# A change to a kernel

A Trainium2 kernel in raw Bass. Each change is traced through the code before it is run; then its result is given, and at the end why.

## The inputs

From the reference program:

~~~python
D_MODEL = 1024
BATCH = 1
SEQ = 256
DEPTH = 2
HEAD_DIM = 64
ROPE_THETA = 500000.0
ROT_DIM = HEAD_DIM // 4
GRID_W = 64
EPS = 1e-6
NEG_INF = -1e30
QBLK = 128
A_HEADS = 3 * D_MODEL // (4 * HEAD_DIM)
A_WIDTH = A_HEADS * HEAD_DIM
A_PATTERNS = ((128, 1), (512, 4), (2048, 16))
B_GROUP_DIM = 64
B_GROUPS = D_MODEL // (4 * B_GROUP_DIM)
B_WIDTH = B_GROUPS * B_GROUP_DIM
B_CHUNK = 128
EVEN_IN = 3 * A_WIDTH + 2 * B_WIDTH
C_HEADS = D_MODEL // (2 * HEAD_DIM)
C_Q_RANK = D_MODEL // 4
C_KV_RANK = D_MODEL // 8
C_NOPE = HEAD_DIM
C_ROPE = HEAD_DIM // 2
C_V = HEAD_DIM
D_HEADS = D_MODEL // (2 * HEAD_DIM)
D_KV_HEADS = 2
D_GROUP = D_HEADS // D_KV_HEADS
D_THETA = 10000.0
ODD_IN = C_Q_RANK + C_KV_RANK + C_ROPE + (D_HEADS + 2 * D_KV_HEADS) * HEAD_DIM
N_EXPERTS = 16
EC_FACTOR = 2
EXPERT_FF = 512
N_Q_HEADS = 8
N_KV_HEADS = 2
GROUP = N_Q_HEADS // N_KV_HEADS
WINDOW = 128
ATTN_BLOCK = WINDOW
Q_WIDTH = N_Q_HEADS * HEAD_DIM
KV_WIDTH = N_KV_HEADS * HEAD_DIM
def setup_inputs(seed=0):
    out = dict(first_inputs(seed))
    for name, value in second_inputs(seed + 1).items():
        if name != "x":
            out[name + "_2"] = value
    return out
def setup_inputs(seed=0):
    import zlib
    import numpy as np
    out = dict(_drawn_inputs(seed))
    spreads = {}
    factors = {'even_gmlp_norm': 2.966,
     'even_b_spatial': 2.881,
     'odd_cq_norm': 8.0,
     'odd_ckv_norm': 8.0,
     'odd_dq_norm': 8.0,
     'odd_dk_norm': 8.0,
     'norm_ffn1_2': 4.677,
     'norm_mix_2': 3.495,
     'norm_ffn2_2': 5.541,
     'attn_sinks_2': 18.126,
     'conv_ln_g_2': 22.343,
     'conv_ln_b_2': 23.126,
     'gate_a_b_2': 51.319,
     'gate_x_b_2': 33.801,
     'norm_final_2': 22.141,
     'conv_b_b_2': 8.0,
     'lru_conv_b_2': 4.944,
     'rel_bias_2': 3.226}
    for name, (base, spread) in spreads.items():
        noise = np.random.default_rng([zlib.crc32(name.encode()), seed]).standard_normal(out[name].shape)
        drawn = base * np.exp(spread * noise) if base else spread * noise
        out[name] = jnp.asarray(drawn.astype(out[name].dtype))
    for name, factor in factors.items():
        out[name] = (out[name] * factor).astype(out[name].dtype)
    return out
~~~

## The kernel

This version passes the check below. Parts that the changes do not touch are left out, as marked.

~~~python
from contextlib import ExitStack
import concourse.bass as bass
import numpy as np
from concourse import mybir
F32 = mybir.dt.float32
F32R = mybir.dt.float32r
ACT = mybir.ActivationFunctionType
ALU = mybir.AluOpType
AX = mybir.AxisListType
P = 128
T = 256
NT = T // P
D = 1024
KD = D // P
# ... lines 15 to 21 left out
FT = FF // P
UNITS = 3 * FT
UNIT = SLOT // 4
NEAR = 64
# ... lines 26 to 47 left out
    at, out = 0, {}
# ... lines 49 to 55 left out
def build(nc, stream, ahead, params, consts, buckets, final_rows, x_in, out):
    ctx = ExitStack()
    with ctx:
        def sb(name, shape, dt=F32):
            return ctx.enter_context(nc.sbuf_tensor(name, shape, dt))
        def sem(name):
            return ctx.enter_context(nc.semaphore(name))
        ring = sb("ring", [P, RING, SLOT])
        x = sb("x", [P, NT, D])
        xn_base = nc.sbuf_base
        xn = sb("xn", [P, NT, D])
        hT_base = nc.sbuf_base
        hT = sb("hT", [P, KD, T])
        cat_base = nc.sbuf_base
        cat = sb("cat", [P, NT, D])
        cat_tail = sb("cat_tail", [P, SLOT // 2])
        par = sb("par", [P, NPARAM])
        con = sb("con", [P, NCONST])
        work_base = nc.sbuf_base
        work = sb("work", [P, 14848])
        stat = sb("stat", [P, 256])
        kept_base = nc.sbuf_base
        kept_slot = sb("kept_slot", [P, SLOT])
        bank = [ctx.enter_context(nc.psum_tensor(f"bank{i}", [P, 512], F32)) for i in range(8)]
        spread = nc.dram_tensor("spread", [8, SPAN], F32)
        def pc(name):
            return par[:, PCOL[name][0]:PCOL[name][1]]
        def cc(name):
            return con[:, CCOL[name][0]:CCOL[name][1]]
        ident, flip = cc("ident"), cc("flip")
        gains = pc("gains").rearrange("p (n k) -> p n k", k=KD)
        W = work
        def region(at, shape):
            n = int(np.prod(shape))
            ap = W[:, at:at + n]
            if len(shape) == 2:
                return ap.rearrange("p (a b) -> p a b", a=shape[0])
            if len(shape) == 3:
                return ap.rearrange("p (a b c) -> p a b c", a=shape[0], b=shape[1])
            return ap
        def part(name, base, at, shape):
# ... lines 97 to 104 stand in the diff
                     for b, (base, at) in enumerate(((kept_base, 0), (kept_base, 2 * UNIT), (work_base, 12352)))]
        rec_left = part("rec_left", work_base, 2048, [KD, T])
        TMP = 14848 - 3072
        PROBS = {"a": region(8704, (3, 2, NT * T)), "c": region(9728, (3, 2, NT * T)), "s": region(TMP, (3, 2, NT * T))}
        PROBS_T = {"a": region(11776, (2, 2 * NT * T)), "s": region(9728, (2, 2 * NT * T)), "c": cat}
        const_in = sem("const_in")
        params_in = sem("params_in")
        x_loaded = [sem("x0_loaded"), sem("x1_loaded")]
        first_in = [sem(f"first{u}_in") for u in range(3)]
        row_power_in = sem("row_power_in")
        slot_in = [sem(f"slot_in{i}") for i in range(RING)]
        slot_used = [sem(f"slot_used{i}") for i in range(RING)]
        x_ready = sem("x_ready")
        x_half = sem("x_half")
        x_part = sem("x_part")
        tail_done = sem("tail_done")
        scatter_part = sem("scatter_part")
        z_done = sem("z_done")
        sq_act, sq_dve = sem("sq_act"), sem("sq_dve")
        power_in = sem("power_in")
        power_out = sem("power_out")
        xn_done = [sem("xn0_done"), sem("xn1_done")]
        turned = sem("turned")
        turn_out = [sem("turn_out_act"), sem("turn_out_dve")]
        turn_src = sem("turn_src")
        proj_done = [sem("proj0_done"), sem("proj1_done")]
        proj_free = [sem("proj0_free"), sem("proj1_free")]
        dve_step = sem("dve_step")
        gelu_done = sem("gelu_done")
        gating_in = sem("gating_in")
        gating_done = sem("gating_done")
        scores_done = sem("scores_done")
        masked_done = sem("masked_done")
        squared = sem("squared")
        heads_out = sem("heads_out")
        probs_done = sem("probs_done")
        probs_turned = sem("probs_turned")
        probsT_done = sem("probsT_done")
        heads_done = sem("heads_done")
        norm_done = sem("norm_done")
        cat_hi, cat_low = sem("cat_hi"), sem("cat_low")
        route_pe, route_act, route_dve = sem("route_pe"), sem("route_act"), sem("route_dve")
        staged = sem("staged")
        ahead_in = [sem(f"ahead_in{i}") for i in range(AHEAD)]
        ahead_used = sem("ahead_used")
        gathered = sem("gathered")
        hcur_out = [sem("hcur_out_act"), sem("hcur_out_dve")]
        expert_gu = sem("expert_gu")
        expert_silu = sem("expert_silu")
        expert_act = sem("expert_act")
        expert_turned = sem("expert_turned")
        expert_actT = sem("expert_actT")
        y_out = [sem("y_out_act"), sem("y_out_dve")]
        scattered = sem("scattered")
        scatter_added = sem("scatter_added")
        turn_hi = sem("turn_hi")
        turn_lo = sem("turn_lo")
        hi_done = sem("hi_done")
        lo_done = sem("lo_done")
# ... lines 164 to 169 stand in the diff
        bucket_in = sem("bucket_in")
        spread_done = sem("spread_done")
        spread_ready = sem("spread_ready")
        spread_out = sem("spread_out")
        rows_in = sem("rows_in")
        rec_in, pad_clear = sem("rec_in"), sem("pad_clear")
        v_turned = sem("v_turned")
        v_out = sem("v_out")
        silu_done = sem("silu_done")
        tap_done = sem("tap_done")
        conv_done = sem("conv_done")
        conv_turned = sem("conv_turned")
        ln_done = sem("ln_done")
        rec_done = sem("rec_done")
        rec_gates = sem("rec_gates")
        rec_act = sem("rec_act")
        rec_dve = sem("rec_dve")
        rec_out = sem("rec_out")
        rec_hi, rec_lo = sem("rec_hi"), sem("rec_lo")
        final_in = sem("final_in")
        stored = sem("stored")
        def ge(eng, s, v):
            if v > 0:
                eng.wait_ge(s, v)
        def slot(n):
            return ring[:, n % RING, :]
        def loaded(eng, n):
            eng.wait_ge(slot_in[n % RING], 16 * (n // RING + 1))
        def used(eng, n):
            eng.wait_ge(slot_used[n % RING], n // RING + 1)
        def release(ins, n):
            ins.then_inc(slot_used[n % RING], 1)
        dve_steps = [0]
        def step(eng, ins):
            ins.then_inc(dve_step, 1)
            dve_steps[0] += 1
            eng.wait_ge(dve_step, dve_steps[0])
        def norm_groups(q):
# ... lines 208 to 244 left out
        uA = region(0, (NT, FF))
        A_Z, A_QK, A_V = 0, 512, 2048
        late = region(13824, (4, T))
# ... lines 248 to 250 left out
        uC = region(0, (NT, 1280))
        upq = region(2560, (NT, 768))
        kc = region(4096, (NT, C_HEADS, C_DIM))
        vC = region(13824, (NT, 512))
        qcT = region(5632, (C_HEADS, T))
        kcT = region(7680, (C_HEADS, T))
# ... lines 257 to 276 left out
        uS = region(0, (NT, 768))
        glu = region(1536, (4, T + KW - 1))
        gluf = W[:, 1536:1536 + 4 * (T + KW - 1)]
        gate_s = region(2680, (2, T))
        qkS = region(3192, (6, T))
        bias_s = region(4728, (S_HEADS, 2 * T))
        vS = region(2680, (NT, P))
        silu_s = region(1536, (4, T))
        conv_s = [cat[:, c // 2, 512 + (c % 2) * T:512 + (c % 2 + 1) * T] for c in range(4)]
        onehot = W[0:32, 8824:8824 + SPAN]
        off_mask = W[0:8, 9336:9336 + SPAN]
        spread_sb = W[0:8, 9848:9848 + SPAN]
        S1_GROUPS = pair_groups([(lambda t, b=b: uS[:, t, b * P:(b + 1) * P], P, qkS[:, b, :]) for b in range(4)]
                                + [(lambda t, b=b: dkkS[:, t, 2 * b:2 * b + 2, :].rearrange("p a b -> p (a b)"), P,
                                    qkS[:, 4 + b, :]) for b in range(2)], backward=(4,))
        gate_r = region(0, (KD, T))
        pad_r = region(2048, (KD, T + LW - 1))
        pad_rf = W[:, 2048:2048 + KD * (T + LW - 1)]
        rec = region(4120, (KD, T))
        dec = region(6168, (KD, T))
        inp = region(8216, (KD, T))
        tnh = region(10264, (KD, T))
        spare = pad_rf[:, 0:2048].rearrange("p (a b) -> p a b", a=KD)
        pick = region(8192, (NT, 512))
        pickg = region(9216, (NT, 512))
        putT = region(10240, (GRP, T))
        hcur = region(11264, (KD, P))
        pcur = region(12288, (T,))
        ybuf = region(12544, (D,))
        scan_a, scan_b, chosen, placed = (W[0:E, 12544 + T * i:12544 + T * (i + 1)] for i in range(4))
        ones = W[0:E, 13568:13568 + T]
        silu_e = region(13568, (2, P))
        act_e = region(13824, (2, P))
        actT_e = region(14080, (2, P))
        pick_g = region(14336, (NT, P))
        aff = region(14592, (NT, E))
        posT = region(14624, (NT, E))
        top8 = W[0:E, 14656:14664]
        ahead_buf = [region(0, (SLOT,)), region(SLOT, (SLOT,)),
                     nc.alloc_sbuf_tensor_at("ahead2", [P, SLOT], F32, offset=xn_base),
# ... lines 317 to 322 stand in the diff
                             ("n3", route_groups(3)), ("n4", norm_groups(4)), ("n5", norm_groups(5)),
                             ("s1", S1_GROUPS), ("cat_s", cat_groups(2)), ("n6", norm_groups(6)),
                             ("n7", norm_groups(7)), ("n8", norm_groups(8)), ("n9", norm_groups(9))):
            TURN_AT[name] = (len(TURNS), len(TURNS) + len(groups))
            TURNS += groups
        SPLIT_TURNS = ("n0", "cat_a", "n2", "n4", "cat_s", "n6", "n7", "n8", "n9")
        TURN_DONE, totals = [], {}
        for name, (first, end) in TURN_AT.items():
            for g in range(first, end):
                signal = turn_lo if name in SPLIT_TURNS else turn_out[g % 2]
                totals[signal.name] = totals.get(signal.name, 0) + 1
                TURN_DONE.append((signal, totals[signal.name]))
        def turn_pe(pe, name, lo=0, hi=None):
            first, end = TURN_AT[name]
            for g in range(first + lo, end if hi is None else first + hi):
                if g >= 4:
                    pe.wait_ge(*TURN_DONE[g - 4])
                for src, at, rows, cols in TURNS[g][0]:
                    out = bank[g % 4][0:rows, at:at + cols]
                    if name == "s1" and g == end - 1:
                        last = nc.tensor.matmul(out, src, flip, start=True, stop=True)
                    else:
                        last = nc.tensor.transpose(out, src, ident)
                last.then_inc(turned, 1)
        def turn_evac(eng, which, name, lo=0, hi=None):
            first, end = TURN_AT[name]
            for g in range(first + lo, end if hi is None else first + hi):
                if g % 2 != which:
                    continue
                eng.wait_ge(turned, g + 1)
                for dst, (rows, at, n), gain in TURNS[g][1]:
                    src = bank[g % 4][0:rows, at:at + n]
                    if which == 0:
                        last = nc.scalar.activation(dst, src, ACT.Copy, scale=1.0 if gain is None else gain)
                    elif gain is None:
                        last = nc.vector.tensor_copy(dst, src)
                    else:
                        last = nc.vector.tensor_scalar(dst, src, gain, None, ALU.mult)
                last.then_inc(turn_out[which], 1)
        CAT_FROM = {"cat_a": 3, "cat_s": 2}
        NEAR_TURNS = ("n4", "n6", "n7", "n8", "n9")
        def near(left, k):
            return left[:, KD - 1 - k, :]
        def split_evac(eng, which, name, j):
            g = TURN_AT[name][0] + j - CAT_FROM.get(name, 0)
            if which == 0:
# ... lines 369 to 372 left out
            for kk in range(2):
                k = 2 * j + kk
                src = bank[g % 4][:, kk * T:(kk + 1) * T]
                if name in NEAR_TURNS:
                    high, low = near(near_hi, k), near(near_lo, k)
                else:
                    high, low = hT_hi[:, k, :], left_lo[:, k, :]
                gain = None if name.startswith("cat") else gains[:, int(name[1:]), k:k + 1]
                if which == 0:
                    last = nc.scalar.activation(high, src, ACT.Copy, scale=1.0 if gain is None else gain)
                elif gain is None:
                    last = nc.vector.tensor_tensor(low, src, high.bitcast(F32), ALU.subtract)
                else:
                    last = nc.vector.scalar_tensor_tensor(low, src, gain, high.bitcast(F32), ALU.mult,
                                                          ALU.subtract)
            last.then_inc(turn_lo if which else turn_hi, 1)
# ... lines 389 to 392 left out
        def gate_unit(f):
            return max(3 * f - 1, 0)
        def up_unit(f):
            return max(3 * f, 1)
        def down_unit(f):
            return min(3 * f + 4, UNITS - 1)
        PASS = 8
        PASS_UNITS = 3 * PASS
# ... lines 401 to 407 left out
        UNIT_BASE, LOW_BASE = {}, {}
        for name in STAGE_UNITS:
            UNIT_BASE[name] = sum(STAGE_UNITS[i] for i in UNIT_BASE)
# ... lines 411 to 415 left out
        def high_buf(name, u):
            if name in ("r_in", "r_out"):
                return rec_units[(u + (16 if name == "r_out" else 0)) % 3][0][:, :]
            return unit_hi[:, (UNIT_BASE[name] + u) % SPLIT, :]
        def low_buf(name, u):
            if name in ("r_in", "r_out"):
                return rec_units[(u + (16 if name == "r_out" else 0)) % 3][1][:, :]
            return unit_lo[:, (UNIT_BASE[name] + u) % SPLIT, :]
        def split_high(act, name, u, it=0):
            n = START[name] + u // 4
            if name == "a_in" and u < 3:
                act.wait_ge(first_in[u], 16)
            elif u % 4 == 0 or (name == "a_in" and u == 3):
                act.wait_ge(slot_in[n % RING], 16 * (n // RING + 1) + 16 * it)
            if u >= depth(name) or name in FOLLOWS_UNITS or name == "r_out":
                act.wait_ge(unit_used, UNIT_BASE[name] + u - depth(name) + 1 + PASS_UNITS * it)
            nc.scalar.activation(high_buf(name, u), raw_unit(name, u), ACT.Copy).then_inc(hi_done, 1)
        def split_low(v, name, u, it=0):
            n = START[name] + u // 4
            v.wait_ge(hi_done, UNIT_BASE[name] + u + 1 + PASS_UNITS * it)
            low = nc.vector.tensor_tensor(low_buf(name, u), raw_unit(name, u), high_buf(name, u).bitcast(F32),
                                          ALU.subtract)
            low.then_inc(slot_used[n % RING] if slot_end(name, u) else lo_done, 1)
        def high_ready(pe, name, u, it=0):
            pe.wait_ge(hi_done, UNIT_BASE[name] + u + 1 + PASS_UNITS * it)
        def low_ready(pe, name, u, it=0):
# ... lines 442 to 444 left out
            else:
                pe.wait_ge(lo_done, LOW_BASE[name] + low_count(name, u) + (PASS_UNITS - RING) * it)
# ... lines 447 to 460 left out
        def up(n, tiles, first, base, stride, width, last):
            return (n, tiles, lambda k: slot(n)[:, base + k * stride:base + k * stride + width],
# ... lines 463 to 472 left out
        stage("c_up", [up(n, 2, 0, 0, 768, 512, False), up(n, 2, 0, 512, 768, 256, False),
                       up(n, 1, 2, 1536, 0, 512, False), up(n, 1, 2, 2048, 0, 512, True)])
# ... lines 475 to 505 left out
        def split_proj_pe(pe, name, after=None, rows_done=None):
# ... lines 507 to 509 left out
            for m in range(first, end):
# ... lines 511 to 514 left out
                if m in LAST_ADDS and name in TAILS and name != "r_out":
                    for t in range(NT):
                        for j in range(4):
                            u = 4 * (m - first) + j
                            high = high_buf(name, u).rearrange("p (k c) -> p k c", k=2)
                            low = low_buf(name, u).rearrange("p (k c) -> p k c", k=2)
                            high_ready(pe, name, u)
                            low_ready(pe, name, u)
                            for kk in range(2):
                                for left, right in ((left_hi, high), (left_lo, high), (left_hi, low)):
                                    mm = nc.tensor.matmul(proj_bank(m, t)[:, 0:width],
                                                          left[:, 2 * j + kk, t * P:(t + 1) * P], right[:, kk, 0:width],
                                                          start=(j == 0 and kk == 0 and right is high and left is left_hi),
                                                          stop=(j == 3 and kk == 1 and right is low),
                                                          skip_group_check=True)
                            if t == 1:
                                mm.then_inc(unit_used, 1)
# ... lines 532 to 536 left out
                for j in range(4):
                    u = 4 * (m - first) + j
                    high = high_buf(name, u).rearrange("p (k c) -> p k c", k=2)
                    low = low_buf(name, u).rearrange("p (k c) -> p k c", k=2)
# ... lines 541 to 543 left out
                    if name == "r_out" and u == 7:
                        low_ready(pe, name, u)
                        for t in range(NT):
                            for kk in range(2):
                                for left, right in ((left_hi, high), (left_lo, high), (left_hi, low)):
                                    mm = nc.tensor.matmul(proj_bank(m, t)[:, 0:width],
                                                          left[:, 2 * j + kk, t * P:(t + 1) * P], right[:, kk, 0:width],
                                                          start=False, stop=(kk == 1 and right is low), skip_group_check=True)
                            mm.then_inc(unit_used if t else tail_done, 1)
                        continue
                    for kk in range(2):
                        for t in range(NT):
                            for left in (left_hi, left_lo):
                                nc.tensor.matmul(proj_bank(m, t)[:, 0:width], left[:, 2 * j + kk, t * P:(t + 1) * P],
                                                 high[:, kk, 0:width], start=(j == 0 and kk == 0 and left is left_hi),
                                                 stop=False, skip_group_check=True)
                    low_ready(pe, name, u)
                    for kk in range(2):
                        for t in range(NT):
                            mm = nc.tensor.matmul(proj_bank(m, t)[:, 0:width], left_hi[:, 2 * j + kk, t * P:(t + 1) * P],
                                                  low[:, kk, 0:width], start=False, stop=(j == 3 and kk == 1),
                                                  skip_group_check=True)
                    mm.then_inc(unit_used, 1)
                    if after is not None:
                        after(m - first, j)
        def split_proj(eng, which, name, dst=None, midway=None, after=None, among=None, evac=None):
            first, end = PROJ_AT[name]
            part_of = split_low if which else split_high
            for j in range(4):
                if j == 2 and midway is not None:
                    midway()
                if j >= TURNED_FROM.get(SPLIT_PROJ[name], 0):
                    if evac is not None:
                        evac(eng, j)
                    elif name not in ("a_out", "s_out"):
                        split_evac(eng, which, SPLIT_PROJ[name], j)
                if j >= EARLY or name not in STAGE_AFTER.values():
                    part_of(eng, name, j)
            for m in range(first, end):
# ... lines 583 to 587 left out
                if dst is not None and dst(m - first) is not None:
                    proj_copy_one(eng, m, which, dst(m - first))
                if after is not None:
                    after(m - first)
        def proj_out(eng, m, t):
            if split_stage(m):
                name, c = split_stage(m)
                eng.wait_ge(unit_used, UNIT_BASE[name] + (6 + 2 * c if name == "s_out" else 4 * c + 4))
# ... lines 596 to 600 left out
        def proj_copy_one(eng, m, t, dst, scalar=None):
# ... lines 602 to 605 left out
            if t == 0 or scalar:
                nc.scalar.activation(dst, src, ACT.Copy).then_inc(proj_free[t], 1)
# ... lines 608 to 674 left out
        def norm_act(act, p, name):
            scratch, stage = W[:, 0:1024] if p == 10 else W[:, 13824:14848], STAGE_AFTER.get(name)
            if stage in EARLY_STAGES:
                for u in range(EARLY):
                    split_high(act, stage, u)
# ... lines 680 to 704 left out
            nc.scalar.activation(xn[:, 0, 0:512], x[:, 0, 0:512], ACT.Copy, scale=stat[:, RS:RS + 1]).then_inc(xn_done[0], 1)
            if late:
                act.wait_ge(*X_SOURCE[p])
                split_high(act, stage, 0)
            act.wait_ge(power_out, POWERS[name + "b"] + 1)
            nc.scalar.activation(xn[:, 1, 512:1024], x[:, 1, 512:1024], ACT.Copy,
                                 scale=stat[:, RS + 1:RS + 2]).then_inc(xn_done[0], 1)
            if late:
                split_high(act, stage, 1)
        SCALED = {q: 2 * i for i, q in enumerate((0, 2, 4, 5, 6, 7, 8, 9))}
        def xn_act(act, at, src=None):
            for half in range(2):
                cols = slice(512 * half, 512 * half + 512)
                nc.scalar.activation(xn[:, 0, cols], (x[:, 0, :] if src is None else src)[:, cols], ACT.Copy,
                                     scale=stat[:, at:at + 1]).then_inc(xn_done[0], 1)
        def xn_dve(v, at, src=None):
# ... lines 721 to 786 left out
        def double_norm_act(act):
# ... lines 788 to 801 left out
            split_high(act, "ffn0", 0)
            act.wait_ge(power_out, POWERS["f0"] + 1)
            xn_act(act, ZR + 2, zs[0])
            split_high(act, "ffn0", 1)
# ... lines 806 to 902 left out
        def weigh_pe(pe, name, i):
            g, heads = PAIR_AT[name] + i, HEADS[name][2 * i:2 * i + 2]
            ge(pe, cat_low, g - 1)
            for s in range(NT):
                for hh in range(2):
# ... lines 908 to 910 left out
                    mm = nc.tensor.matmul(bank[2 + g % 2][64 * hh:64 * hh + 64, 0:T], heads[hh][2](s),
                                          PROBS_T[name][:, g % 2, at:at + T], start=(s == 0), stop=(s == NT - 1),
                                          skip_group_check=True)
# ... lines 914 to 945 left out
        def probsT_act(act, name, i):
            g = PAIR_AT[name] + i
            ge(act, heads_done, g - 1)
            for hh in range(2):
                act.wait_ge(probs_turned, 2 * g + hh + 1)
                nc.scalar.activation(PROBS_T[name][:, g % 2, hh * 512:(hh + 1) * 512], bank[hh][:, :],
                                     ACT.Copy).then_inc(probsT_done, 1)
        def heads_hi_act(act, name, i):
            g = PAIR_AT[name] + i
            act.wait_ge(heads_done, g + 1)
            nc.scalar.activation(hT_hi[:, i, :], bank[2 + g % 2][:, 0:T], ACT.Copy).then_inc(cat_hi, 1)
# ... lines 957 to 1223 left out
        def c_mix_act(act):
            def squares(c):
                n = 512 if c == 1 else P
                for t in range(NT):
# ... lines 1228 to 1230 left out
                    if c == 2:
                        last = nc.scalar.activation(uC[:, t, 1152:1280], src[:, P:2 * P], ACT.Copy)
# ... lines 1233 to 1291 left out
        def moe_pe(pe, l, n0):
# ... lines 1293 to 1324 left out
            def group(g, first):
                seen = 4 * l + g
                later = 0 if first else 32 * (g - 1)
                for e in range(GRP):
# ... lines 1329 to 1341 left out
                    for half, n in enumerate((na, nb)):
# ... lines 1343 to 1345 left out
                        for kk in range(4):
                            for j in range(4):
                                mm = nc.tensor.matmul(bank[4 + e % 2][32 * j:32 * j + 32, 0:256],
# ... lines 1349 to 1351 left out
                                                      skip_group_check=True)
# ... lines 1353 to 1363 left out
                    for j in range(4):
                        for i in range(4):
                            mm = nc.tensor.matmul(bank[7][32 * i:32 * i + 32, 0:256],
                                                  actT_e[:, e % 2, j * CAP:(j + 1) * CAP],
                                                  w[:, j, i * 256:(i + 1) * 256], start=(j == 0), stop=(j == 3),
                                                  skip_group_check=True)
# ... lines 1370 to 1379 left out
                for i in range(4):
                    t, half = reversed(divmod(i, 2)) if l else divmod(i, 2)
                    mm = nc.tensor.matmul(bank[2 * t + half][:, :], pcur[:, t * P:(t + 1) * P],
                                          ybuf[:, half * 512:(half + 1) * 512], start=first, stop=True,
                                          skip_group_check=True)
# ... lines 1385 to 1390 left out
        def hcur_act(act, l, q, g=0):
            act.wait_ge(gathered, 8 * l + 1 + 2 * g)
            for k in range(4):
                last = nc.scalar.activation(hcur[:, k, :], bank[4][:, k * P:(k + 1) * P], ACT.Copy,
                                            scale=gains[:, q, k:k + 1])
            last.then_inc(hcur_out[0], 1)
        def moe_act(act, l, n0):
# ... lines 1398 to 1405 left out
            def others():
                act.wait_ge(route_pe, s + 4)
                nc.scalar.activation(pcur, bank[0][:, 0:T], ACT.Copy)
                nc.scalar.activation(putT[:, 1, :], bank[0][:, T:2 * T], ACT.Copy).then_inc(route_act, 1)
            def group(g, first):
                seen = 4 * l + g
                for e in range(GRP):
                    nd = moe_slots(n0, e, first)[2]
                    act.wait_ge(expert_gu, 4 * seen + e + 1)
                    nc.scalar.activation(silu_e[:, e % 2, :], bank[4 + e % 2][:, 0:P], ACT.Silu).then_inc(expert_silu, 1)
# ... lines 1416 to 1421 left out
                    for i in range(2):
                        last = nc.scalar.activation(ybuf[32 * e:32 * e + 32, i * 256:(i + 1) * 256],
                                                    bank[7][32 * i:32 * i + 32, 0:256], ACT.Copy)
# ... lines 1425 to 1427 left out
                    if first and e == 2 and l == 1:
                        act.dma_start(W[:, 0:D], bass.AP(tensor=final_rows.tensor, offset=0, ap=[[0, P], [1, D]]))\
# ... lines 1430 to 1497 left out
                    nc.vector.tensor_tensor(act_e[:, e % 2, :], silu_e[:, e % 2, :], bank[4 + e % 2][:, P:2 * P],
                                            ALU.mult).then_inc(expert_act, 1)
                    v.wait_ge(expert_turned, 4 * seen + e + 1)
                    nc.vector.tensor_copy(actT_e[:, e % 2, :], bank[6][:, 0:P]).then_inc(expert_actT, 1)
                    if e == 0:
                        v.wait_ge(scattered, seen + 1)
                    if nd is None:
                        v.wait_ge(ahead_used, AHEAD * l + HELD.index((e, 2)) + 1)
                    else:
                        v.wait_ge(slot_used[nd % RING], nd // RING + 1 + (0 if first else 2 * (g - 1)))
                    for i in range(2, 4):
                        last = nc.vector.tensor_copy(ybuf[32 * e:32 * e + 32, i * 256:(i + 1) * 256],
                                                     bank[7][32 * i:32 * i + 32, 0:256])
                    last.then_inc(y_out[1], 1)
                    if first and e == 1:
                        others()
            group(0, True)
            with v.Fori(1, E // GRP) as g:
                hcur_dve(v, l, q, g)
                group(g, False)
            for i in range(4):
                t, cols = HALVES[i] if l else ROWS[i]
                if i == 3:
                    v.wait_ge(scattered, 4 * l + 5)
                else:
                    v.wait_ge(scatter_part, 12 * l + 10 + i)
                xs = x[:, t, cols]
                nc.vector.tensor_tensor(xs, bank[2 * t + cols.start // 512][:, :], xs,
                                        ALU.add).then_inc(scatter_added if i == 3 else x_part, 1)
                if l == 1:
                    weighted_part(v, i)
        def moe_pool(pool, l):
            pool.wait_ge(route_act, 2 * l + 2)
            pool.wait_ge(route_dve, 6 * l + 6)
            with pool.Fori(1, E // GRP) as g:
                pool.wait_ge(scattered, 4 * l + g + 1)
                for t in range(NT):
                    nc.gpsimd.tensor_copy(pick_g[:, t, :], W[:, bass.ds(g * P + 8192 + 512 * t, P)])
# ... lines 1536 to 1563 stand in the diff
                high_ready(pe, name, u, it)
                pe.wait_ge(ffn_act, base + f + 1 + PASS * it)
                if f == FT - 1:
                    low_ready(pe, name, u, it)
                    for i in range(4):
                        t, half = divmod(i, 2)
                        for left, right in ((act_hi, high), (act_lo, high), (act_hi, low)):
                            mm = nc.tensor.matmul(bank[2 * t + half][:, :], left[:, f % 2, t * P:(t + 1) * P],
                                                  right[:, half * 512:(half + 1) * 512], start=False,
                                                  stop=(right is low), skip_group_check=True)
                        mm.then_inc(unit_used if i == 3 else tail_done, 1)
                    return
                for j in range(4):
                    t, half = j // 2, j % 2
                    for left in (act_hi, act_lo):
                        nc.tensor.matmul(bank[j][:, :], left[:, f % 2, t * P:(t + 1) * P],
                                         high[:, half * 512:(half + 1) * 512],
                                         start=(f == 0 and left is act_hi), stop=False, skip_group_check=True)
                low_ready(pe, name, u, it)
                for j in range(4):
                    t, half = j // 2, j % 2
                    mm = nc.tensor.matmul(bank[j][:, :], act_hi[:, f % 2, t * P:(t + 1) * P],
                                          low[:, half * 512:(half + 1) * 512], start=False,
                                          stop=False, skip_group_check=True)
                mm.then_inc(unit_used, 1)
            gate_up(0)
            gate_up(1)
            down(0)
            with pe.Fori(0, 2) as it:
                for f in range(2, 2 + PASS):
                    gate_up(f, it)
                    down(f - 1, it)
            for f in range(2 + 2 * PASS, FT):
                gate_up(f)
                down(f - 1)
            down(FT - 1)
        def ffn_act_engine(act, i):
            base, name = FT * i, f"ffn{i}"
            def tile(f, it=0):
# ... lines 1603 to 1613 stand in the diff
            tile(1)
            with act.Fori(0, 2) as it:
                for f in range(2, 2 + PASS):
                    tile(f, it)
            for f in range(2 + 2 * PASS, FT):
                tile(f)
        def ffn_dve(v, i):
            base, name = FT * i, f"ffn{i}"
            def tile(f, it=0):
# ... lines 1623 to 1633 stand in the diff
                nc.vector.tensor_tensor(act_lo[:, f % 2, :], act_f[:, f % 2, :], act_hi[:, f % 2, :].bitcast(F32),
                                        ALU.subtract).then_inc(ffn_act, 1)
            for j in range(4):
                split_evac(v, 1, FFN_TURNS[name], j)
            tile(0)
            tile(1)
            with v.Fori(0, 2) as it:
                for f in range(2, 2 + PASS):
                    tile(f, it)
            for f in range(2 + 2 * PASS, FT):
                tile(f)
            if NEXT_FFN.get(name):
                ahead_low(v, NEXT_FFN[name])
            if name == "ffn0":
                v.wait_ge(x_ready, 3)
            for i in range(4):
                t, cols = ROWS[i]
                if i == 3:
                    v.wait_ge(unit_used, UNIT_BASE[name] + UNITS)
                else:
                    v.wait_ge(tail_done, TAIL_AT[name] + i)
                xs = x[:, t, cols]
                nc.vector.scalar_tensor_tensor(xs, bank[i][:, :], 0.5, xs, ALU.mult,
                                               ALU.add).then_inc(x_ready if i == 3 else x_part, 1)
        conv_bank = [bank[0], bank[1]]
        convw = pc("convw").rearrange("p (c j) -> p c j", c=4)
        OPS = [(c, j) for c in range(4) for j in range(KW + 1)]
        odd_s = kept_slot[:, 0:4 * T].rearrange("p (c t) -> p c t", c=4)
        def s_mix_pe(pe):
            n0 = START["s_in"]
            places = [(n0, 0, P), (n0, 2 * P, 3 * P), (n0 + 1, 0, P), (n0 + 1, 2 * P, 3 * P)]
            for c, (n, av, ag) in enumerate(places):
                if c % 2 == 0:
                    loaded(pe, n)
                w = slot(n).rearrange("p (k c) -> p k c", k=KD)
                for at, col in ((0, av), (T, ag)):
                    for k in range(KD):
                        if c == 0 and at == 0 and k % 2 == 0:
# ... lines 1672 to 1701 left out
            for u, (c, j) in enumerate(MIXED_UNITS):
                high = high_buf("s_out", u).rearrange("p (k c) -> p k c", k=2)
                low = low_buf("s_out", u).rearrange("p (k c) -> p k c", k=2)
# ... lines 1705 to 1713 left out
                if (c, j) == MIXED_UNITS[-1]:
                    low_ready(pe, "s_out", u)
                    for t in range(NT):
                        for kk in range(2):
                            for left, right in ((hT_hi, high), (cat_lo, high), (hT_hi, low)):
                                mm = nc.tensor.matmul(proj_bank(first + c, t)[:, :], left[:, 2 * j + kk, t * P:(t + 1) * P],
                                                      right[:, kk, :], start=False, stop=(kk == 1 and right is low),
                                                      skip_group_check=True)
                        mm.then_inc(unit_used if t else tail_done, 1)
                    break
                for kk in range(2):
                    for t in range(NT):
                        for left in (hT_hi, cat_lo):
                            nc.tensor.matmul(proj_bank(first + c, t)[:, :], left[:, 2 * j + kk, t * P:(t + 1) * P],
                                             high[:, kk, :], start=(j == 0 and kk == 0 and left is hT_hi), stop=False,
                                             skip_group_check=True)
                low_ready(pe, "s_out", u)
                for kk in range(2):
                    for t in range(NT):
                        mm = nc.tensor.matmul(proj_bank(first + c, t)[:, :], hT_hi[:, 2 * j + kk, t * P:(t + 1) * P],
                                              low[:, kk, :], start=False, stop=(j == 3 and kk == 1), skip_group_check=True)
                mm.then_inc(unit_used, 1)
        def s_mix_act(act):
# ... lines 1737 to 1749 left out
            for t in range(NT):
                src = bass.AP(tensor=spread, offset=1 + P * t, ap=[[1, P], [SPAN, S_HEADS], [1, T]])
# ... lines 1752 to 1758 left out
            nc.scalar.activation(vS[:, :, :].rearrange("p a b -> p (a b)"), bank[7][:, 0:T], ACT.Copy).then_inc(v_out, 1)
            turn_evac(act, 0, "s1")
            attend_act(act, "s")
            def conv_silu():
                for j in (2, 3):
                    g = TURN_AT["cat_s"][0] + j - 2
                    act.wait_ge(turned, g + 1)
                    for kk in range(2):
                        c = 2 * j - 4 + kk
                        last = nc.scalar.activation(silu_s[:, c, :], bank[g % 4][:, kk * T:(kk + 1) * T], ACT.Silu,
                                                    bias=pc("lnb")[:, c:c + 1], scale=pc("lng")[:, c:c + 1])
                    last.then_inc(silu_done, 1)
                for j in (2, 3):
                    act.wait_ge(silu_done, j - 1)
                    nc.scalar.activation(hT_hi[:, 2 * j:2 * j + 2, :], silu_s[:, 2 * j - 4:2 * j - 2, :],
                                         ACT.Copy).then_inc(turn_hi, 1)
            for u in range(4):
                split_high(act, "s_out", u)
            conv_silu()
            for u in range(4, 8):
                split_high(act, "s_out", u)
# ... lines 1780 to 1859 left out
        def r_mix_pe(pe):
            turns = TURN_AT["n8"][0]
            def halves(g):
                for i in range(2):
                    u, out = 2 * g + i, bank[(g + 4) % 8][:, i * T:(i + 1) * T]
                    high = high_buf("r_in", u).rearrange("p (k c) -> p k c", k=KD)
                    low = low_buf("r_in", u).rearrange("p (k c) -> p k c", k=KD)
                    high_ready(pe, "r_in", u)
                    for k in range(KD):
                        if u == 0 and k % 2 == 0:
                            pe.wait_ge(*TURN_DONE[turns + k // 2])
                        nc.tensor.matmul(out, high[:, k, :], near(near_hi, k), start=(k == 0), stop=False)
                        nc.tensor.matmul(out, high[:, k, :], near(near_lo, k), start=False, stop=False)
                    low_ready(pe, "r_in", u)
                    for k in range(KD):
                        mm = nc.tensor.matmul(out, low[:, k, :], near(near_hi, k), start=False, stop=(k == KD - 1))
                    mm.then_inc(unit_used, 1)
# ... lines 1877 to 1897 left out
        def r_mix_act(act):
            for j in range(4):
                split_evac(act, 0, "n8", j)
            split_high(act, "r_in", 2)
# ... lines 1902 to 1905 left out
            split_high(act, "r_in", 3)
            act.wait_ge(pad_clear, 1)
            for g in range(4):
                act.wait_ge(unit_used, UNIT_BASE["r_in"] + 2 * g + 2)
                nc.scalar.activation(pad_r[:, 2 * g:2 * g + 2, LW - 1:], bank[4 + g][:, :].rearrange("p (a b) -> p a b", a=2),
                                     ACT.Copy).then_inc(rec_in, 1)
                split_high(act, "r_in", 2 * g + 4)
                if g < 3:
                    split_high(act, "r_in", 2 * g + 5)
        def r_gelu_act(act, g):
            act.wait_ge(unit_used, UNIT_BASE["r_in"] + 2 * g + 10)
            nc.scalar.activation(gate_r[:, 2 * g:2 * g + 2, :].rearrange("p a b -> p (a b)"), bank[g][:, :],
                                 ACT.Gelu_apprx_tanh).then_inc(wide_act, 1)
        def r_gates_act(act):
# ... lines 1920 to 1929 left out
            split_high(act, "r_in", 11)
            act.wait_ge(rec_act, 11)
            nc.scalar.activation(dec, dec, ACT.Exp).then_inc(rec_act, 1)
            split_high(act, "r_in", 12)
            act.wait_ge(rec_act, 12)
            nc.scalar.activation(spare, dec, ACT.Square).then_inc(rec_act, 1)
            split_high(act, "r_in", 13)
            act.wait_ge(rec_dve, 4)
            nc.scalar.activation(tnh, tnh, ACT.Sqrt, scale=-1.0).then_inc(rec_act, 1)
            for u in (14, 15):
                split_high(act, "r_in", u)
            for g in range(3):
                r_gelu_act(act, g)
            for u in range(2):
                split_high(act, "r_out", u)
            r_gelu_act(act, 3)
            split_high(act, "r_out", 2)
            for j in range(4):
                act.wait_ge(rec_out, j + 1)
                nc.scalar.activation(rec_left[:, 2 * j:2 * j + 2, :], tnh[:, 2 * j:2 * j + 2, :], ACT.Copy).then_inc(rec_hi, 1)
            for u in range(3, 8):
                split_high(act, "r_out", u)
        def r_mix_dve(v):
# ... lines 1953 to 1975 left out
            base = len(OPS) - 1
            for g in range(4):
                split_low(v, "r_in", 2 * g + 3)
                v.wait_ge(rec_in, g + 1)
                for i in range(2 * LW):
# ... lines 1981 to 1985 left out
                    else:
                        v.wait_ge(tap_done, base + 2 * (LW - 1) * g + i - 1)
# ... lines 1988 to 2088 left out
        def _(act):
# ... lines 2090 to 2118 left out
            act.dma_start(W[:, 0:D], bass.AP(tensor=final_rows.tensor, offset=D, ap=[[0, P], [1, D]]))\
# ... lines 2120 to 2241 left out
        w, at = s[n].reshape(P, KD, 512), 0
# ... lines 2243 to 2320 left out
~~~

## The check

Each version is built for the chip and then run in the instruction-level simulator with its race detector on. The run must end, and the outputs must be finite and agree with the reference within bounds. A version can fail by a data race, a semaphore race, a deadlock, NaN or inf, wrong values, a read of memory that it has not written, or a refusal by the build. The simulator fills memory that was never written with NaN and refuses most reads of bytes that still belong to an earlier tile.

## Change 1, to the kernel above

~~~diff
--- before.py
+++ after.py
@@ -97,8 +97,8 @@
             return nc.alloc_sbuf_tensor_at(name, [P] + shape, F32R, offset=base + 4 * at)
         hT_hi = part("hT_hi", hT_base, 0, [KD, T])
         norm_lo, cat_lo = part("norm_lo", cat_base, 0, [KD, T]), part("cat_lo", xn_base, 0, [KD, T])
-        near_hi = nc.alloc_sbuf_tensor_at("near_hi", [P, KD, T], F32R, offset=hT_base - NEAR)
-        near_lo = nc.alloc_sbuf_tensor_at("near_lo", [P, KD, T], F32R, offset=cat_base - NEAR)
+        near_both = nc.alloc_sbuf_tensor_at("near_both", [P, 2, KD, T], F32R, offset=hT_base - NEAR)
+        near_hi, near_lo = near_both[:, 0, :, :], near_both[:, 1, :, :]
         act_hi, act_lo = part("act_hi", work_base, 3072, [2, T]), part("act_lo", work_base, 3584, [2, T])
         unit_hi, unit_lo = part("unit_hi", work_base, 5632, [SPLIT, UNIT]), part("unit_lo", work_base, 9728, [SPLIT, UNIT])
         rec_units = [[part(f"rec_unit{b}_{i}", base, at + i * UNIT, [UNIT]) for i in range(2)]
@@ -164,6 +164,8 @@
         unit_used = sem("unit_used")
         ffn_product = sem("ffn_product")
         ffn_silu = sem("ffn_silu")
+        ffn_half = sem("ffn_half")
+        ffn_sum = sem("ffn_sum")
         ffn_act = sem("ffn_act")
         wide_done = sem("wide_done")
         wide_act, wide_dve = sem("wide_act"), sem("wide_dve")
@@ -317,6 +319,7 @@
                      nc.alloc_sbuf_tensor_at("ahead3", [P, SLOT], F32, offset=cat_base), kept_slot]
         silu_f = region(2048, (2, T))
         act_f = region(2560, (2, T))
+        sum_f = region(5120, (2, T))
         TURNS, TURN_AT = [], {}
         for name, groups in (("n0", norm_groups(0)), ("a", A_GROUPS), ("cat_a", gated_group()), ("n1", route_groups(1)),
                              ("n2", norm_groups(2)), ("c1", C1_GROUPS), ("c2", C2_GROUPS), ("c3", C3_GROUPS),
@@ -1536,28 +1539,31 @@
                 nc.gpsimd.tensor_copy(pcur, W[:, bass.ds(g * T + 10240, T)]).then_inc(staged, 1)
         NEXT_FFN = {"ffn1": "ffn2", "ffn2": "r_in"}
         FFN_TURNS = {"ffn0": "n4", "ffn1": "n6", "ffn2": "n7", "ffn3": "n9"}
+        def hidden_bank(f, which):
+            return bank[4 + 2 * (f % 2) + which]
         def ffn_pe(pe, i):
             base, name = FT * i, f"ffn{i}"
             turns = TURN_AT[FFN_TURNS[name]][0]
-            def hidden(f, u, at, it):
-                out = bank[4 + f % 4][:, at:at + T]
+            def hidden(f, u, which, it):
+                out = hidden_bank(f, which)
                 high = high_buf(name, u).rearrange("p (k c) -> p k c", k=KD)
                 low = low_buf(name, u).rearrange("p (k c) -> p k c", k=KD)
                 high_ready(pe, name, u, it)
                 for k in range(KD):
                     if u == 0 and k % 2 == 0:
                         pe.wait_ge(*TURN_DONE[turns + k // 2])
-                    nc.tensor.matmul(out, high[:, k, :], near(near_hi, k), start=(k == 0), stop=False)
-                    nc.tensor.matmul(out, high[:, k, :], near(near_lo, k), start=False, stop=False)
+                    nc.tensor.matmul(out[:, :], high[:, k, :], near_both[:, :, KD - 1 - k, :], start=(k == 0), stop=False,
+                                     skip_group_check=True)
                 low_ready(pe, name, u, it)
                 for k in range(KD):
-                    mm = nc.tensor.matmul(out, low[:, k, :], near(near_hi, k), start=False, stop=(k == KD - 1))
+                    mm = nc.tensor.matmul(out[:, 0:T], low[:, k, :], near(near_hi, k), start=False, stop=(k == KD - 1),
+                                          skip_group_check=True)
                 mm.then_inc(unit_used, 1)
             def gate_up(f, it=0):
-                if f >= 4:
-                    pe.wait_ge(ffn_act, base + f - 3 + PASS * it)
+                if f >= 2:
+                    pe.wait_ge(ffn_act, base + f - 1 + PASS * it)
                 hidden(f, gate_unit(f), 0, it)
-                hidden(f, up_unit(f), T, it)
+                hidden(f, up_unit(f), 1, it)
             def down(f, it=0):
                 u = down_unit(f)
                 high, low = high_buf(name, u), low_buf(name, u)
@@ -1603,11 +1609,17 @@
                 if f + 1 < FT:
                     split_high(act, name, gate_unit(f + 1), it)
                     split_high(act, name, up_unit(f + 1), it)
-                split_high(act, name, down_unit(f), it)
-                act.wait_ge(unit_used, UNIT_BASE[name] + up_unit(f) + 1 + PASS_UNITS * it)
                 if f >= 2:
                     act.wait_ge(ffn_act, base + f - 1 + PASS * it)
-                nc.scalar.activation(silu_f[:, f % 2, :], bank[4 + f % 4][:, 0:T], ACT.Silu).then_inc(ffn_silu, 1)
+                def lower_half(which, u):
+                    act.wait_ge(unit_used, UNIT_BASE[name] + u + 1 + PASS_UNITS * it)
+                    nc.scalar.activation(sum_f[:, f % 2, :], hidden_bank(f, which)[:, T:2 * T], ACT.Copy).then_inc(ffn_half, 1)
+                lower_half(0, gate_unit(f))
+                split_high(act, name, down_unit(f), it)
+                act.wait_ge(ffn_sum, 2 * (base + f) + 1 + 2 * PASS * it)
+                nc.scalar.activation(silu_f[:, f % 2, :], sum_f[:, f % 2, :], ACT.Silu).then_inc(ffn_silu, 1)
+                act.wait_ge(ffn_silu, base + f + 1 + PASS * it)
+                lower_half(1, up_unit(f))
             for j in range(4):
                 split_evac(act, 0, FFN_TURNS[name], j)
             tile(0)
@@ -1623,11 +1635,18 @@
                 if f + 1 < FT:
                     split_low(v, name, gate_unit(f + 1), it)
                     split_low(v, name, up_unit(f + 1), it)
+                total = sum_f[:, f % 2, :]
+                def add_halves(which):
+                    v.wait_ge(ffn_half, 2 * (base + f) + 1 + which + 2 * PASS * it)
+                    nc.vector.tensor_tensor(total, hidden_bank(f, which)[:, 0:T], total, ALU.add).then_inc(ffn_sum, 1)
+                add_halves(0)
                 split_low(v, name, down_unit(f), it)
                 v.wait_ge(ffn_silu, base + f + 1 + PASS * it)
+                add_halves(1)
                 if f >= 2:
                     v.wait_ge(unit_used, UNIT_BASE[name] + down_unit(f - 2) + 1 + PASS_UNITS * it)
-                up = bank[4 + f % 4][:, T:2 * T]
+                v.wait_ge(ffn_sum, 2 * (base + f + 1) + 2 * PASS * it)
+                up = total
                 nc.vector.tensor_tensor(act_f[:, f % 2, :], silu_f[:, f % 2, :], up, ALU.mult).then_inc(ffn_product, 1)
                 nc.vector.tensor_tensor(act_hi[:, f % 2, :], silu_f[:, f % 2, :], up, ALU.mult).then_inc(ffn_product, 1)
                 v.wait_ge(ffn_product, 2 * (base + f + 1) + 2 * PASS * it)
~~~

### Trace

**Step 1. The hunks.**
- H1: `near_hi` and `near_lo` become slices of one tensor `near_both` [P, 2, KD, T], F32R, at `hT_base - NEAR`.
- H2: new semaphores `ffn_half` and `ffn_sum`.
- H3: new `sum_f = region(5120, (2, T))`, work words 5120 to 5631.
- H4: `hidden_bank` gives bank 4 + 2·(f%2) + which. `hidden` sends 512 moving columns per high matmul and 256 per low one. The `gate_up` wait changes to f >= 2 and `base + f - 1`.
- H5: ACT `tile` copies the second half of each bank to `sum_f`, and silu now reads `sum_f`. The `ffn_act` wait stays, and `split_high` of the down unit moves between the copy and the silu.
- H6: DVE `tile` adds the bank's first half to `sum_f` twice. `up` becomes `total`.

**Step 2. H1 addresses.** One half is 8·256·4 = 8192 bytes. `hT` is [P, 8, 256] F32, also 8192 bytes, and `cat_base` is taken right after it. The second half starts at hT_base − 64 + 8192, which is cat_base − 64, the old address of `near_lo`, given allocation without padding; 8192 is a multiple of any plausible alignment. Even a gap would leave the pair self-consistent, since every writer and reader goes through the same names. The end is cat_base + 8128, inside `cat`. `near(left, k)` indexes a three-dimensional view, and `split_evac` writes both halves through it.

**Step 3. The moving operand.** `near_both[:, :, KD - 1 - k, :]` is [128, 2, 256], with step 2048 elements and then 1. Partitions come from dim 0, and both later steps stay inside the tensor's own row. It gives 512 columns, the maximum for one matmul and exactly one 2 KiB bank. The output `out[:, :]` is [128, 512] F32. Does the builder insist on equal ranks? The counts agree at 512; the Trainium skill does not say, and no printed line shows such a check. Both operands are F32R as before.

**Step 4. Are both halves written before they are read?** At u == 0, k = 0, 2, 4, 6, PE waits for `TURN_DONE[turns + k // 2]`. n4, n6, n7 and n9 are all in SPLIT_TURNS, so the signal is `turn_lo`, incremented by the DVE subtract that reads `high`. One wait therefore covers high and low of k and k+1. The old second matmul relied on that same signal, and the joint read needs no more.

**Step 5. Accumulation.** For a gate in bank 4, k = 0 has start=True over all 512 columns, which clears the bank's bits and then sets them all. k = 1..7 add. The low matmuls add to columns 0:256, whose bits are set. Left becomes high·hi + low·hi and right becomes high·lo, so their sum is the old result. Columns 256:512 never receive a stop. The skill's PSUM page says last_mm has no observable effect, and `skip_group_check=True` is on every matmul here. Gate and up are in different banks, so neither start disturbs the other.

**Step 6. Bank reuse.** f=0 uses banks 4,5; f=1 uses 6,7; f=2 uses 4,5. `gate_up(2)` waits for ffn_act >= base+1, the end of tile 0. At f=9, it=1 the wait is base+8+8 = base+16 for global tile 17, meaning tiles 0 to 15 are done. PASS is 8, so parity survives the loop. Tile f's `ffn_act` follows both DVE adds, and these follow both ACT copies, so all four readers are covered.

Banks 5, 6 and 7 are now written sooner, with no wait at f = 0, 1. Could an earlier stage still be reading them? The first gate matmul waits for turn 0, whose transposes take xn of both row tiles. Those rows are scaled by a full-row statistic of x, so the preceding output additions into x must have completed. In ffn1 to ffn2, the last tile reaches x through `ffn_act` and down(FT-1). The MoE's banks 4 to 7 were drained before the put matmuls that feed x. No opening appears.

**Step 7. Collisions within a tile.** ACT copies bank 4 columns 256:512 after unit_used covers the gate unit, while PE writes bank 5. DVE reads bank 4 only after `ffn_half` = 2(base+f)+1. ACT reads bank 5 after `ffn_sum` and after the up unit; DVE reads it after `ffn_half` = 2(base+f)+2. ACT may go on to bank 6 for the next tile while DVE reads 5: different banks.

**Step 8. `sum_f` hazards.** The order is ACT copy, DVE add (ffn_sum odd), ACT silu, then `act.wait_ge(ffn_silu, base + f + 1 + ...)` on its own completion, ACT copy over it, DVE add, DVE wait for ffn_sum = 2(base+f+1), two products. The second copy cannot overtake the silu read. Tile f+2 uses the same half; its first copy follows `ffn_act` >= base+f+1, signalled after `ffn_product` confirms both products. `silu_f` is also behind that wait. For f = 0, 1 of a later FFN, the gate's unit_used descends from the previous FFN's end through x.

**Step 9. Semaphore counts.** `ffn_half` is raised only by ACT and `ffn_sum` only by DVE, two per tile each. For global tile 10 (f=2, it=1), the ACT wait is 2(base+2)+1+16 = 2(base+10)+1. That agrees. Each wait counts a single in-order producer.

**Step 10. Deadlock.** Unit order is g0=0, u0=1, g1=2, u1=3, d0=4, g2=5, u2=6, d1=7, matching PE order. With depth 4, tile 0 on ACT splits 2,3, copies after unit 0, and splits 4, which needs unit 0. DVE has split 2,3 low before waiting. Tile 1 splits 5 and 6, needing units 1 and 2, both free of `ffn_act`; 7 needs unit 3. Tile 2 splits 8, needing unit 4 = down(0), which needs only tile 0; 9 needs unit 5, from `gate_up(2)`, which also needs tile 0. In general 3f+2 needs down(f−2), 3f+3 needs gate f, and 3f+4 needs up f. `gate_up(f)` asks only for tile f−2. At the last tile, UNITS−1 = 3f+2 has the same need as before. DVE's wait for the first half comes before low of the down unit, but PE needs that low only after `ffn_act`. No cycle.

**Step 11. Space of `sum_f`.** act_lo ends at word 4096 and `unit_hi` begins at 5632, so 5120 to 5631 lie free among FFN buffers. Outside it, `ahead_buf[1]`, `kc`, `bias_s` and `rec` overlap, but each crosses or ends at 5632. `bias_s` (4728 to 8823), `ahead_buf[1]` and `rec` also cover `unit_hi` words, so they could not be live mid-FFN already. `kc` belongs to the C mixer, finished before x feeds n4. The loads' wait lines are left out, so this rests on the overlap.

**Step 12. Legality.** Each DVE add has one PSUM input and one SBUF input, with F32 output in place. ACT reads PSUM and writes F32 SBUF. Both are allowed.

**Step 13. Weighing.** No printed line gives a fault. The riskiest access is the second copy into `sum_f` over the silu's input, closed by `act.wait_ge(ffn_silu, base + f + 1 + PASS * it)`; next is the earlier use of banks 5 to 7, closed by the turn waits. What remains is a builder check on the moving shape or the unclosed half bank. The forecast is a pass.

Verdict before the run: it passes the check (chance of passing: 84 in 100).

### Result

The version passed the check. It also gave the right result on a Trainium2 chip.

## Why change 1 passed

A near version read memory that it had not written, or went out of bounds:

~~~text
RuntimeError: Attempt to read data for sbuf tensor near_both_54 (id: 22) accessed memory that's potentially conflicting with
  - near_hi_52 (line 100, 
~~~

From that version to this one:

~~~diff
--- before.py
+++ after.py
@@ -98,7 +98,6 @@
         hT_hi = part("hT_hi", hT_base, 0, [KD, T])
         norm_lo, cat_lo = part("norm_lo", cat_base, 0, [KD, T]), part("cat_lo", xn_base, 0, [KD, T])
-        near_hi = nc.alloc_sbuf_tensor_at("near_hi", [P, KD, T], F32R, offset=hT_base - NEAR)
-        near_lo = nc.alloc_sbuf_tensor_at("near_lo", [P, KD, T], F32R, offset=cat_base - NEAR)
         near_both = nc.alloc_sbuf_tensor_at("near_both", [P, 2, KD, T], F32R, offset=hT_base - NEAR)
+        near_hi, near_lo = near_both[:, 0, :, :], near_both[:, 1, :, :]
         act_hi, act_lo = part("act_hi", work_base, 3072, [2, T]), part("act_lo", work_base, 3584, [2, T])
         unit_hi, unit_lo = part("unit_hi", work_base, 5632, [SPLIT, UNIT]), part("unit_lo", work_base, 9728, [SPLIT, UNIT])
~~~

The place that could most easily have broken is ownership of the bytes behind the joint moving operand. PE now reads `near_both[:, :, KD - 1 - k, :]`, while `split_evac` writes through `near(near_hi, k)` and `near(near_lo, k)`. The line that keeps this right is `near_hi, near_lo = near_both[:, 0, :, :], near_both[:, 1, :, :]`: writer and reader use one tensor.

The near version kept `near_hi` and `near_lo` as separate `alloc_sbuf_tensor_at` tensors and laid `near_both` over the same addresses. The halves matched: 8·256·4 = 8192 bytes each, so the second half starts at `cat_base - NEAR`. Yet the simulator stopped a read of `near_both_54` as conflicting with `near_hi_52`. Bytes written under one name belong to that tensor, and most reads through another tensor are refused. That rule comes from the message and the check's wording, not from a skill page. The message is cut off after `near_hi_52`; `near_lo` as the next entry is likely.

The other new risk, the second copy into `sum_f` over the silu's input, is closed by `act.wait_ge(ffn_silu, base + f + 1 + PASS * it)`, and bank reuse by `pe.wait_ge(ffn_act, base + f - 1 + PASS * it)`.

The trace in hindsight. The forecast was right. Step 2 decided it: "every writer and reader goes through the same names", the very property the near version lacked; step 4 added the order of writes before the joint read. Step 11 is sound where it says the overlapping regions "each crosses or ends at 5632": `kc` is region(4096, (2, 8, C_DIM)), and with C_DIM = C_NOPE + C_ROPE = 96, whose own line is left out, it ends at 4096 + 1536 = 5632, where `qcT` begins. `rec`, 4120 to 6167, crosses, as do `bias_s`, 4728 to 8823, and `ahead_buf[1]` if SLOT is 4096. But its list of overlapping regions is incomplete: it misses `uA = region(0, (NT, FF))`, whose rows must hold 2048 + 768 = 2816 words, so that two rows reach at least word 5632 and cover `sum_f`. `uA` belongs to the A mixer, so the omission did not change the forecast. Steps 6, 10 and 11 leaned on left-out lines: the norm's reads of x, the unit depth and the load waits. The run settles the doubts about operand rank and about columns 256:512 without a stop.

To carry over. When one operand is widened to span two buffers placed by address, check that every writer and reader reaches those bytes through the same tensor, since matching addresses alone did not satisfy the simulator here.
